# A change to a kernel

A Trainium2 kernel in raw Bass. Each change is traced through the code before it is run; then its result is given, and at the end why.

## The inputs

From the reference program:

~~~python
D_MODEL = 1024
BATCH = 1
SEQ = 2048
DEPTH = 1
MEM_LEN = 256
EPS = 1e-6
D_MIX = D_MODEL
RET_W = D_MIX // 4
RET_HEADS = 4
RET_HEAD_DIM = RET_W // RET_HEADS
RET_CHUNK = 128
ROPE_BASE = 10000.0
SSD_W = D_MIX // 2
SSD_HEAD_DIM = 64
SSD_HEADS = SSD_W // SSD_HEAD_DIM
SSD_GROUPS = 2
SSD_STATE = 128
SSD_CONV = 4
SSD_CHUNK = 128
SSD_XBC_W = SSD_W + 2 * SSD_GROUPS * SSD_STATE
S5_W = D_MIX - RET_W - SSD_W
S5_GROUP = 16
S5_GROUPS = S5_W // S5_GROUP
S5_STATE = 64
IN_SIZES = (RET_W, RET_W, RET_W, RET_W, SSD_W, SSD_XBC_W, SSD_HEADS, S5_W)
IN_COLS = RET_W * 4 + SSD_W + SSD_XBC_W + SSD_HEADS + S5_W
CROSS_HEADS = 4
CROSS_HEAD_DIM = D_MODEL // CROSS_HEADS
MOE_GROUPS = 4
EXPERTS_PER_GROUP = 8
N_EXPERTS = MOE_GROUPS * EXPERTS_PER_GROUP
TOP_K_INNER = 2
D_EXPERT = D_MODEL // 2
MOE_BLOCK = 128
kernel_name = "hybrid_ret_ssd_s5_hmoe"
F32 = jnp.float32
~~~

The reference program's inputs, by name, type and shape:

~~~text
x: float32 [1, 2048, 1024]
mem: float32 [1, 256, 1024]
norm_mix_g: float32 [1, 1024]
w_in: float32 [1, 1024, 2824]
ret_gn_g: float32 [1, 256]
ssd_conv_w: float32 [1, 4, 1024]
ssd_conv_b: float32 [1, 1024]
ssd_dt_bias: float32 [1, 8]
ssd_A_log: float32 [1, 8]
ssd_D: float32 [1, 8]
ssd_norm_g: float32 [1, 512]
s5_A_re: float32 [1, 16, 64]
s5_A_im: float32 [1, 16, 64]
s5_B_re: float32 [1, 16, 64, 16]
s5_B_im: float32 [1, 16, 64, 16]
s5_C_re: float32 [1, 16, 16, 64]
s5_C_im: float32 [1, 16, 16, 64]
s5_log_step: float32 [1, 16]
s5_D: float32 [1, 256]
s5_w_glu: float32 [1, 256, 256]
s5_b_glu: float32 [1, 256]
w_out: float32 [1, 1024, 1024]
norm_cross_g: float32 [1, 1024]
mem_norm_g: float32 [1024]
w_cq: float32 [1, 1024, 1024]
w_ck: float32 [1, 1024, 1024]
w_cv: float32 [1, 1024, 1024]
w_co: float32 [1, 1024, 1024]
norm_ffn_g: float32 [1, 1024]
w_route_group: float32 [1, 1024, 4]
b_route_group: float32 [1, 4]
w_route_expert: float32 [1, 1024, 32]
b_route_expert: float32 [1, 32]
w_gate: float32 [1, 32, 1024, 512]
w_up: float32 [1, 32, 1024, 512]
w_down: float32 [1, 32, 512, 1024]
norm_final_g: float32 [1024]
~~~

## The kernel

This version passes the check below. Parts that the changes do not touch are left out, as marked.

~~~python
from contextlib import ExitStack
import concourse.bass as bass
from concourse import mybir
import numpy as np
F32 = mybir.dt.float32
F16 = mybir.dt.float16
I32 = mybir.dt.int32
U32 = mybir.dt.uint32
ALU = mybir.AluOpType
ACT = mybir.ActivationFunctionType
AX = mybir.AxisListType
P = 128
D = 1024
KT = D // P
T = 2048
NCH = T // P
GC = 4
NG = NCH // GC
GT = GC * P
EPS = 1e-6
RH, RD = 4, 64
RW = RH * RD
SH, SP_, SN = 8, 64, 128
SW = SH * SP_
# ... lines 25 to 30 left out
NE, NGR, EPG, DE = 32, 4, 8, 512
NB = 2 * T // P + NE
USED_MIN = 2 * T // P
W_SCALE, N_SCALE = 2.0 ** 9, 2.0 ** 5
UNSCALE = 1.0 / (W_SCALE * N_SCALE)
K_ID, K_LE, K_GT, K_ONE, K_LT, K_IOTA = 0, 128, 256, 384, 512, 640
K_TOK = K_IOTA + P
K_GAM = K_TOK + NCH
K_HALF = K_GAM + 2 * RD
# ... lines 40 to 63 left out
def bc(ap, axis, n):
    a = ap.unsqueeze(axis)
    s = list(a.shape)
    s[axis] = n
    return a.to_broadcast(s)
# ... lines 69 to 79 left out
    def __init__(self, eng, sem, turn=0, per=0):
        self.eng, self.sem, self.turn, self.per, self.n = eng, sem, turn, per, 0
# ... lines 82 to 87 left out
def mixer_projections(nc, env, dram):
    x, w_in, cat, u_scr = dram["x"], dram["w_in"][0], dram["cat"], dram["u_scr"]
# ... lines 90 to 92 left out
    with ExitStack() as ctx:
        def sb(name, shape, dt=F32):
            return ctx.enter_context(nc.sbuf_tensor(name, shape, dt))
        held = []
        def sem(name):
            held.append(nc.alloc_semaphore(name))
            return held[-1]
        wi = sb("wi", [P, 2, KT, COLS], F16)
        cst = sb("cst_a", [P, K_IOTA])
        gam = sb("gam", [P, 2 * RD])
        nhalf = sb("nhalf", [P, 64])
# ... lines 104 to 112 left out
        ss = sb("ss_a", [P, GC])
        ms = sb("ms_a", [P, GC])
        rstd = sb("rstd_a", [P, GC])
# ... lines 116 to 130 left out
        Y = sb("Y", [P, GC, RW + SW])
# ... lines 132 to 143 left out
        junk = segin[:, :, :].rearrange("p h l -> p (h l)")
# ... lines 145 to 151 left out
        bank = [ctx.enter_context(nc.psum_tensor(f"bankA{i}", [P, 512], F32)) for i in range(8)]
# ... lines 153 to 156 left out
        c_ld, x_ld, r_ld = sem("consts_a_loaded"), sem("x_loaded"), sem("rope_loaded")
# ... lines 158 to 171 left out
        ctx.enter_context(nc.allow_non_contiguous_dma(reason="gains by rows, loaded once"))
        block = ctx.enter_context(nc.Block())
        @block.sync
        def _(sp):
            xv = x[0].rearrange("(g c p) d -> g p c d", c=GC, p=P)
# ... lines 177 to 327 left out
        def _(dve):
            def norm(g):
                dve.wait_ge(sq_done, g * GC + GC)
                dve.tensor_scalar(ms[:, :], ss[:, :], 1.0 / D, EPS, ALU.mult, ALU.add).then_inc(ms_done, 1)
                dve.wait_ge(rs_done, g + 1)
                for c in range(GC):
                    dve.tensor_scalar(xg[:, c, :], xg[:, c, :], rstd[:, c:c + 1], None, ALU.mult).then_inc(xs_done, 1)
# ... lines 335 to 454 left out
        def _(pe):
            pe.wait_ge(c_ld, 16 * 14)
            with pe.Fori(0, NG) as g:
# ... lines 458 to 495 left out
                for c in range(GC):
                    tok = slice(c * P, (c + 1) * P)
# ... lines 498 to 562 left out
GQ = 4
# ... lines 564 to 567 left out
def split_rows(pool, room, nearest, rest, steps, before, gain=None):
# ... lines 569 to 576 left out
class Memory:
    def __init__(self, dram, sb, sem, bank, keys_t, values, wq, rooms_v):
        self.dram, self.bank, self.keys_t, self.values, self.wq = dram, bank, keys_t, values, wq
        self.wk, self.wv = wq[:, :, :, :].rearrange("p h k n -> p (h k n)").bitcast(F32).rearrange("p (k n) -> p k n", k=KT), rooms_v
        self.mem, self.mT = sb("mem_t", [P, MT, D]), sb("mT", [P, KT, MEM])
        self.ident, self.nhalf, self.mem_gain, self.cross_gain = sb("cst_m", [P, P]), sb("nhalf_m", [P, MT]), sb("gm", [P, KT]), sb("g_cross", [P, KT])
        self.ss, self.ms, self.rs = sb("ss_m", [P, MT]), sb("ms_m", [P, MT]), sb("rs_m", [P, MT])
        self.junk = self.mT[:, :, :].rearrange("p a b -> p (a b)").rearrange("p (m d) -> p m d", m=MT)
        self.stage = [self.mem[:, :, :], self.junk]
        self.ld, self.k_ld, self.v_ld = sem("mem_loaded"), sem("w_ck_loaded"), sem("w_cv_loaded")
        self.sq, self.msd, self.rsd, self.xs = sem("mem_squares"), sem("mem_mean"), sem("mem_rstd"), sem("mem_scaled")
# ... lines 588 to 611 left out
    def norm(self, pool):
        pool.wait_ge(self.ld, 80)
        pool.wait_ge(self.sq, MT)
        pool.tensor_scalar(self.ms[:, :], self.ss[:, :], 1.0 / D, EPS, ALU.mult, ALU.add).then_inc(self.msd, 1)
        pool.wait_ge(self.msd, 1)
        pool.tensor_tensor(self.rs[:, :], self.ms[:, :], self.nhalf[:, :], ALU.pow).then_inc(self.rsd, 1)
        pool.wait_ge(self.rsd, 1)
        for m in range(MT):
            pool.tensor_scalar(self.mem[:, m, :], self.mem[:, m, :], self.rs[:, m:m + 1], None, ALU.mult).then_inc(self.xs, 1)
# ... lines 621 to 625 left out
    def squares(self, act):
        act.wait_ge(self.ld, 80)
        for m in range(MT):
            act.activation(self.junk[:, m, :], self.mem[:, m, :], ACT.Square, accum_out=self.ss[:, m:m + 1]).then_inc(self.sq, 1)
    def take_results(self, act):
# ... lines 631 to 637 left out
        for e in range(0, KT, 2):
            act.wait_ge(self.done, n + 1)
            act.activation(self.keys_t[:, e:e + 2, :], self.bank[n % M_BANKS][:, :].rearrange("p (a b) -> p a b", a=2), ACT.Copy).then_inc(self.taken, 1)
            n += 1
        for m in range(MT):
            for h in range(2):
                act.wait_ge(self.done, n + 1)
                act.activation(self.values[:, m, h * 512:(h + 1) * 512], self.bank[n % M_BANKS][:, :], ACT.Copy).then_inc(self.taken, 1)
# ... lines 646 to 679 left out
def s5_mixer(nc, env, dram, held, keys_t, values, wq):
    DT2 = env["s5_turn"]
    with ExitStack() as ctx:
        def sb(name, shape, dt=F32):
            return ctx.enter_context(nc.sbuf_tensor(name, shape, dt))
        def sem(name):
            return nc.alloc_semaphore(name)
        cst = sb("cst_b", [P, P])
# ... lines 688 to 721 left out
        bank = [ctx.enter_context(nc.psum_tensor(f"bankB{i}", [P, 512], F32)) for i in range(4)]
# ... lines 723 to 725 left out
        no_rows = sb("no_rows", [P, D])
        memory = Memory(dram, sb, sem, [vbank[:, i, :, :].rearrange("p k b -> p (k b)") for i in range(M_BANKS)], keys_t, values, wq, rooms_v)
        ld, u_ld = sem("s5_params_loaded"), sem("s5_u_loaded")
# ... lines 729 to 735 left out
        pre, gelu, gt_done, gt_taken, glu_done, glu_b, sig, s5_out, st = (
            sem("s5_plus_Du"), sem("s5_gelu"), sem("s5_gT_done"), sem("s5_gT_taken"), sem("s5_glu_done"),
            sem("s5_glu_bias"), sem("s5_sigmoid"), sem("s5_out"), sem("s5_stored"))
        y_clear = sem("ybuf_cleared")
        ctx.enter_context(nc.allow_non_contiguous_dma(reason="gains by rows, loaded once"))
        block = ctx.enter_context(nc.Block())
        @block.sync
        def _(sp):
# ... lines 744 to 751 left out
            sp.dma_start(step[:, :], dram["s5_log_step"][0].partition_broadcast(P)).then_inc(ld, 16)
            sp.dma_start(cst[:, :], dram["cst"][:, K_ID:K_ID + P]).then_inc(ld, 16)
            sp.dma_start(d_bc[:, :], dram["s5_D"][0].partition_broadcast(P)).then_inc(ld, 16)
            sp.dma_start(b_bc[:, :], dram["s5_b_glu"][0].partition_broadcast(P)).then_inc(ld, 16)
            sp.dma_start(wglu[:, :, :], dram["s5_w_glu"][0].rearrange("(k p) n -> p k n", p=P)).then_inc(ld, 16)
            memory.weight_loads(sp)
            for h in range(2):
# ... lines 759 to 766 stand in the diff
            sp.wait_ge(st, 32)
            sp.wait_ge(y_clear, 16)
        @block.gpsimd
        def _(pool):
            for h in held:
                pool.sem_clear(h)
            pool.memset(no_rows[:, :], 0.0).then_inc(zeroed, 1)
            pool.memset(BZ[:, :, :], 0.0).then_inc(zeroed, 1)
            pool.memset(CZ[:, :, :], 0.0).then_inc(zeroed, 1)
            memory.norm(pool)
            memory.split_queries(pool)
        @block.vector
        def _(dve):
            ch = Chain(dve, s1)
            tt, ts, stt = dve.tensor_tensor, dve.tensor_scalar, dve.scalar_tensor_tensor
            def do(f, *a):
                ch.post(f(*a))
                ch.wait()
# ... lines 785 to 890 left out
            with dve.Fori(0, S5G // GQ) as q:
# ... lines 892 to 898 left out
                def powers(o, pp, A, B, k):
                    oo = o.rearrange("p g (s c) -> p g s c", c=S5C)
                    for s, M in ((0, A), (1, B)):
                        dst = oo if s == 0 else t5[:, 0:GQ * k * S5C].rearrange("p (g s c) -> p g s c", g=GQ, s=k)
# ... lines 903 to 927 left out
                for h in range(2):
                    dst = Y5[:, h, :, bass.ds(q * GQ * S5C, GQ * S5C)].rearrange("p s (g c) -> p g s c", g=GQ)
# ... lines 930 to 950 left out
        def _(act):
# ... lines 952 to 983 left out
            for j in range(SBL + 1):
                if j < SBL:
# ... lines 986 to 988 left out
                    act.activation(BmT[:, j % 2, :, :], bank[2 + j % 2][:, :].rearrange("p (a b) -> p a b", a=4), ACT.Copy).then_inc(gt_taken, 1)
# ... lines 990 to 1064 left out
def cross_and_router(nc, env, dram, KT_, V_, wq, logits):
    with ExitStack() as ctx:
        def sb(name, shape, dt=F32):
            return ctx.enter_context(nc.sbuf_tensor(name, shape, dt))
        sem = nc.alloc_semaphore
# ... lines 1070 to 1074 left out
        nhalf = sb("nhalf_c", [P, GC])
        C = sb("cat_t", [P, GC, D])
        X = sb("Xc", [P, GC, D])
        H = sb("Hc", [P, GC, D])
# ... lines 1079 to 1086 left out
        ss, ms, rs = sb("ss_c", [P, 2, GC]), sb("ms_c", [P, 2, GC]), sb("rs_c", [P, 2, GC])
        nm, sm = sb("nm", [P, GC, CH]), sb("sm", [P, GC, CH])
        bank = [ctx.enter_context(nc.psum_tensor(f"bankC{i}", [P, 512], F32)) for i in range(8)]
        ld, w_ld, cat_ld, h_ld = sem("c_consts_loaded"), sem("w_out_rest_loaded"), sem("cat_loaded"), sem("x_res_loaded")
        tr, tr_taken = sem("transposes_done"), sem("transposes_taken")
        res, res_taken = sem("residual_products"), sem("residual_added")
        sq, msd, rsd, xs = sem("c_squares"), sem("c_mean"), sem("c_rstd"), sem("c_scaled")
# ... lines 1094 to 1104 left out
        DVE_TURN = env["dve_c"]
        ctx.enter_context(nc.allow_non_contiguous_dma(reason="gains by rows, loaded once"))
# ... lines 1107 to 1109 left out
            return b[:, :].rearrange("p (a n) -> p a n", a=4)
        def scores(c, j):
            return bank[4 * (1 - c % 2) + j]
# ... lines 1113 to 1120 stand in the diff
            sp.dma_start(wr[:, :, 0:NGR], dram["w_route_group"][0].rearrange("(k p) n -> p k n", p=P)).then_inc(ld, 16)
            sp.dma_start(wr[:, :, NGR:], dram["w_route_expert"][0].rearrange("(k p) n -> p k n", p=P)).then_inc(ld, 16)
            sp.dma_start(br[:, 0:NGR], dram["b_route_group"][0].partition_broadcast(P)).then_inc(ld, 16)
            sp.dma_start(br[:, NGR:], dram["b_route_expert"][0].partition_broadcast(P)).then_inc(ld, 16)
# ... lines 1125 to 1130 left out
            sp.dma_start(H[:, :, :], xv[0]).then_inc(h_ld, 16)
# ... lines 1132 to 1137 left out
            def gains(g):
                sp.wait_ge(od, g * KT + KT)
                sp.dma_start(gf, dram["norm_ffn_g"][0].rearrange("(k n) -> k n", k=KT).partition_broadcast(P)).then_inc(gf_ld, 16)
            with sp.Fori(0, NG - 1) as g:
                sp.wait_ge(tr, g * 3 * KT + KT)
                sp.dma_start(C[:, :, :], cv[bass.ds(g + 1, 1)].squeeze(0)).then_inc(cat_ld, 16)
                gains(g)
                sp.wait_ge(xs, g * 2 * GC + 2 * GC)
                sp.dma_start(nv[bass.ds(g, 1)].squeeze(0), X[:, :, :]).then_inc(x_st, 16)
                sp.dma_start(hv[bass.ds(g, 1)].squeeze(0), H[:, :, :]).then_inc(h_st, 16)
                sp.wait_ge(h_st, g * 16 + 16)
                sp.dma_start(H[:, :, :], xv[bass.ds(g + 1, 1)].squeeze(0)).then_inc(h_ld, 16)
            gains(NG - 1)
            sp.wait_ge(xs, NG * 2 * GC)
            sp.dma_start(nv[NG - 1], X[:, :, :]).then_inc(x_st, 16)
            sp.dma_start(hv[NG - 1], H[:, :, :]).then_inc(h_st, 16)
# ... lines 1154 to 1156 left out
        def _(pool):
            pool.wait_ge(ld, 16 * 6)
            def rstd(g, i):
                for c in range(GC):
                    pool.wait_ge(msd, g * 2 * GC + i * GC + c + 1)
                    pool.tensor_tensor(rs[:, i, c:c + 1], ms[:, i, c:c + 1], nhalf[:, 0:1], ALU.pow).then_inc(rsd, 1)
# ... lines 1163 to 1171 left out
        def _(act):
            act.wait_ge(ld, 16 * 6)
            for n in range(KS // 2):
                act.wait_ge(wo_ld[n % 2], n // 2 * 16 + 16)
                act.activation(wo_s[:, 0, 2 * n:2 * n + 2, :], o_rooms[n % 2], ACT.Copy, scale=W_SCALE).then_inc(wo_hi, 1)
            with act.Fori(0, NG) as g:
# ... lines 1178 to 1187 left out
                for i, (A, scale) in enumerate(((A1s[0], N_SCALE), (A1, 1.0))):
                    for c in range(GC):
# ... lines 1190 to 1192 left out
                        act.wait_ge(sq, g * 2 * GC + i * GC + c)
                        act.activation(Pm[:, 0, :, :].rearrange("p h m -> p (h m)"), H[:, c, :], ACT.Square, accum_out=ss[:, i, c:c + 1]).then_inc(sq, 1)
                    for m in range(2 * GC):
                        act.wait_ge(tr, g * 3 * KT + (i + 1) * KT + m + 1)
                        act.activation(turned(A, m), quarters(bank[n % 4]), ACT.Copy, scale=scale).then_inc(tr_taken, 1)
# ... lines 1198 to 1200 left out
                    for e in range(KT):
                        act.wait_ge(qd, g * KT + e + 1)
                        act.activation(A2[:, e, :], bank[n % 4][:, :], ACT.Copy, scale=UNSCALE).then_inc(q_taken, 1)
                        n += 1
                    def take_pt(c):
                        for j in range(2):
                            act.wait_ge(pt, g * 2 * GC + 2 * c + j + 1)
                            act.activation(A1[:, 4 * j:4 * j + 4, c * P:(c + 1) * P], bank[6 + j][:, :].rearrange("p (a b) -> p a b", a=4), ACT.Copy).then_inc(pt_taken, 1)
                    for c in range(GC):
                        for j in range(2):
# ... lines 1211 to 1213 left out
                            for k in range(2):
                                h = 2 * j + k
                                act.activation(Pm[:, c % 2, h, :], scores(c, j)[:, k * MEM:(k + 1) * MEM], ACT.Exp,
                                               bias=nm[:, c, h:h + 1], scale=CD ** -0.5, accum_out=sm[:, c, h:h + 1]).then_inc(p_exp, 1)
# ... lines 1218 to 1220 left out
                    for e in range(KT):
                        act.wait_ge(od, g * KT + e + 1)
                        act.activation(A2s[0][:, e, :], bank[n % 4][:, :], ACT.Copy, scale=O_SCALE).then_inc(o_taken, 1)
                        n += 1
        @block.vector
        def _(dve):
            dve.wait_ge(ld, 16 * 6)
            for n in range(KS // 2):
                dve.wait_ge(wo_hi, n + 1)
                dve.scalar_tensor_tensor(wo_s[:, 1, 2 * n:2 * n + 2, :], o_rooms[n % 2], W_SCALE, wo_s[:, 0, 2 * n:2 * n + 2, :], ALU.mult, ALU.subtract).then_inc(wo_lo, 1)
            with dve.Fori(0, NG) as g:
                ch = Chain(dve, dve_c, g, DVE_TURN)
                def residual(i):
                    for c in range(GC):
                        for j in range(2):
                            dve.wait_ge(res, g * 4 * GC + i * 2 * GC + 2 * c + j + 1)
                            hh = H[:, c, j * 512:(j + 1) * 512]
                            dve.scalar_tensor_tensor(hh, bank[4 + j][:, :], 1.0 / (W_SCALE * O_SCALE), hh, ALU.mult, ALU.add).then_inc(res_taken, 1)
# ... lines 1239 to 1245 left out
                def mean(i, c):
                    dve.wait_ge(sq, g * 2 * GC + i * GC + c + 1)
                    dve.tensor_scalar(ms[:, i, c:c + 1], ss[:, i, c:c + 1], 1.0 / D, EPS, ALU.mult, ALU.add).then_inc(msd, 1)
                def scale(i, c):
                    dve.wait_ge(rsd, g * 2 * GC + i * GC + c + 1)
                    if i == 0:
                        dve.tensor_scalar(X[:, c, :], H[:, c, :], rs[:, i, c:c + 1], None, ALU.mult).then_inc(xs, 1)
                    else:
# ... lines 1254 to 1256 left out
                        dve.scalar_tensor_tensor(x_, h_, rs[:, i, c:c + 1], gf, ALU.mult, ALU.mult).then_inc(xs, 1)
                def rest(m):
                    dve.wait_ge(tr_taken, g * 3 * KT + KT + m + 1)
                    dve.scalar_tensor_tensor(turned(A1s[1], m), quarters(bank[m % 4]), N_SCALE, turned(A1s[0], m), ALU.mult, ALU.subtract).then_inc(hn_lo, 1)
                for m in range(2 * GC):
                    a = KS - 4 if m % 2 else 4
                    dve.wait_ge(tr_taken, g * 3 * KT + m + 1)
                    dve.scalar_tensor_tensor(turned(A1s[1], m)[:, 0:a, :], quarters(bank[m % 4])[:, 0:a, :], O_SCALE, turned(A1s[0], m)[:, 0:a, :], ALU.mult, ALU.subtract).then_inc(cat_lo, 1)
                dve.wait_ge(h_ld, g * 16 + 16)
# ... lines 1266 to 1270 left out
                def probs(c):
# ... lines 1272 to 1274 left out
                    dve.tensor_tensor(Pm[:, c % 2, :, :], Pm[:, c % 2, :, :], bc(sm[:, c, :], 2, MEM), ALU.mult).then_inc(p_ready, 1)
# ... lines 1276 to 1285 left out
                for e in range(KT):
                    dve.wait_ge(o_taken, g * KT + e + 1)
                    dve.scalar_tensor_tensor(A2s[1][:, e, :], bank[e % 4][:, :], O_SCALE, A2s[0][:, e, :], ALU.mult, ALU.subtract).then_inc(o_lo, 1)
# ... lines 1289 to 1291 left out
                dve.tensor_tensor(o, bank[6][:, 0:GC * (NGR + NE)].rearrange("p (c n) -> p c n", c=GC), bc(br[:, :], 1, GC), ALU.add).then_inc(rt_taken, 1)
# ... lines 1293 to 1380 left out
                        a = c * (NGR + NE)
                        ins = pe.matmul(bank[6][:, a:a + NGR + NE], A1[:, kt, c * P:(c + 1) * P], wr[:, kt, :], start=(kt == 0), stop=(kt == KT - 1))
                ins.then_inc(rt, 1)
# ... lines 1384 to 1396 stand in the diff
        sem = nc.alloc_semaphore
        cst = sb("cst_r", [P, K_GAM])
        G4, O4 = sb("G4", [P, NCH, NGR]), sb("O4", [P, NCH, NGR])
        t4 = sb("t4", [P, NCH, NGR])
        e32 = sb("e32", [P, NCH, NGR, EPG])
        E8, t8, m8, O8 = (sb(n, [P, NCH, EPG]) for n in ("E8", "t8", "m8", "O8"))
        c1 = sb("c1", [P, 8, NCH])
        oh = sb("oh", [P, 2, NCH, NE])
        pos = sb("pos", [P, NCH, NE])
        both, before, cum, again = (sb(n, [P, NE, NCH]) for n in ("both", "before", "cum", "again"))
        nblk, start, end, used, rank, eq, t32 = (sb(n, [P, NE]) for n in ("nblk", "start", "end", "used", "rank", "eq", "t32"))
        cols, turns = sb("cols", [P, 6]), sb("turns_f", [P, 1])
        c_expert, c_u, c_block, c_split, c_more, c_half = (cols[:, i:i + 1] for i in range(6))
        bank = [ctx.enter_context(nc.psum_tensor(f"bankR{i}", [P, 512], F32)) for i in range(2)]
        ld, s, a_s, cnt, marks = sem("r_consts"), sem("route_steps"), sem("route_exp"), sem("counts_done"), sem("pairs_marked_r")
# ... lines 1412 to 1419 left out
        def _(sp):
            sp.dma_start(cst[:, :], dram["cst"][:, 0:K_GAM]).then_inc(ld, 16)
        @block.scalar
        def _(act):
            act.wait_ge(s, env["r_marks"][0])
            act.activation(t4[:, :, :], G4[:, :, :], ACT.Exp).then_inc(a_s, 1)
            act.wait_ge(s, env["r_marks"][1])
            act.activation(E8[:, :, :], t8[:, :, :], ACT.Exp).then_inc(a_s, 1)
        @block.vector
        def _(dve):
# ... lines 1430 to 1436 left out
            def do(f, *a):
                ch.post(f(*a))
                ch.wait()
            def first(o, x, m, n, idx, t):
                iota = bc(cst[:, K_IOTA:K_IOTA + n], 1, NCH)
# ... lines 1442 to 1472 left out
            iota = bc(cst[:, K_IOTA:K_IOTA + NE], 1, NCH)
# ... lines 1474 to 1479 left out
            tt(before[:, :, :], cum[:, :, :], both[:, :, :], ALU.subtract).then_inc(marks, 1)
# ... lines 1481 to 1504 left out
            do(tt, c_half, c_half, c_u, ALU.subtract)
            do(ts, c_half, c_half, 2.0, None, ALU.add)
            tt(c_split, c_split, c_half, ALU.mult).then_inc(marks, 1)
            do(ts, turns[:, :], end[:, NE - 1:NE], 1.0 / HB, -0.5 - 0.25, ALU.mult, ALU.add)
            do(ts, turns[:, :], turns[:, :], WHOLE, None, ALU.add)
            do(ts, turns[:, :], turns[:, :], -WHOLE, float(MAX_TURNS), ALU.add, ALU.min)
            do(dve.tensor_copy, plan[:, PL_TURNS:PL_TURNS + 1], turns[0:1, :])
            do(ts, plan[:, PL_MORE:PL_MORE + 1], rank[0:1, NE - 1:NE], -2.0, None, ALU.add)
            dve.wait_ge(cnt, 2)
            do(dve.tensor_copy, plan[:, 0:PL_TURNS], bank[1][0:1, 2 * NE:2 * NE + PL_TURNS])
            do(ts, start[:, :], start[:, :], float(P), None, ALU.mult)
            do(tt, pos[:, :, :], bank[0][:, :].rearrange("p (e c) -> p c e", c=NCH), bc(start[:, :], 1, NCH), ALU.add)
# ... lines 1517 to 1523 stand in the diff
            pe.wait_ge(ld, 16)
            pe.wait_ge(marks, 1)
            pe.matmul(bank[0][:, :], lt, flat(both), start=True, stop=False)
            pe.wait_ge(marks, 2)
            pe.matmul(bank[0][:, :], ones, flat(before), start=False, stop=True)
            pe.matmul(bank[1][:, 0:NE], ones, cum[:, :, NCH - 1], start=True, stop=True).then_inc(cnt, 1)
            pe.wait_ge(marks, 3)
# ... lines 1531 to 1537 stand in the diff
            return ctx.enter_context(nc.sbuf_tensor(name, shape, dt))
        sem = nc.alloc_semaphore
        wg, wu, wd = sb("wg", [P, SLOTS, 2, KT, DE], F16), sb("wu", [P, SLOTS, 2, KT, DE], F16), sb("wd", [P, SLOTS, 2, FT, D], F16)
# ... lines 1541 to 1543 left out
        xr = [sb(f"xr{i}", [P, D]) for i in range(HB)]
        xT = [sb(f"xT{i}", [P, 2, KT, P], F16) for i in range(HB)]
        sg = [sb(f"sg{i}", [P, DE]) for i in range(HB)]
# ... lines 1547 to 1555 stand in the diff
        hi_gu, lo_gu, hi_dn, lo_dn = sem("gate_up_nearest"), sem("gate_up_rest"), sem("down_nearest"), sem("down_rest")
        x_ld = [sem(f"rows_gathered{i}") for i in range(HB)]
# ... lines 1558 to 1565 stand in the diff
            return eng.value_load(plan[0:1, PL_TURNS:PL_TURNS + 1], min_val=MIN_TURNS, max_val=MAX_TURNS)
        def expert_of(eng, b):
            return eng.value_load(plan[0:1, bass.ds(PL_BLOCK + b, 1)], min_val=0, max_val=NE - 1)
# ... lines 1569 to 1571 left out
        def place(p, slot, part):
            _, w, k, a = pieces[p]
            return w[:, slot, part, k:k + a, :]
        def following(eng, b, split):
            v = expert_of(eng, b) + 1
            code = eng.value_load(plan[0:1, bass.ds(PL_SPLIT + b, 1)], min_val=0, max_val=SLOTS)
# ... lines 1578 to 1582 left out
        def _(sp):
            def load(p, e):
                name, _, k, a = pieces[p]
                rows = dram[name][0].rearrange("e (k p) f -> e p k f", p=P)
                sp.dma_start(room(p), rows[bass.ds(e, 1)].squeeze(0)[:, k:k + a, :]).then_inc(w_ld[p], 16)
# ... lines 1588 to 1599 left out
            sp.dma_start(iota[:, :], dram["cst"][:, K_IOTA:K_IOTA + P]).then_inc(ld, 16)
            sp.dma_start(tok[:, :], dram["cst"][:, K_TOK:K_TOK + NCH]).then_inc(ld, 16)
            sp.dma_start(ident[:, :], dram["cst"][:, K_ID:K_ID + P]).then_inc(ld, 16)
# ... lines 1603 to 1605 left out
            for i in range(HB):
                sp.wait_ge(x_ld[i], 16)
# ... lines 1608 to 1610 left out
            more = sp.value_load(plan[0:1, PL_MORE:PL_MORE + 1], min_val=0, max_val=NE - 2)
            with sp.Fori(2, NE) as v:
                with sp.If(v < more + 2):
                    gate_up_rows(v)
                    down_rows(v - 1)
            down_rows(more + 1)
# ... lines 1617 to 1633 stand in the diff
            with eng.Fori(0, MAX_TURNS) as t, eng.If(t < used):
                step(t * HB + 1, 1, t)
                step(t * HB + 2, 0, t + 1)
            last(used * HB + 1, used)
# ... lines 1638 to 1644 stand in the diff
                act.activation(place(p, slot, 0), room(p), ACT.Copy, scale=W_SCALE).then_inc(done, 1)
            def gates_(b):
# ... lines 1647 to 1663 left out
            def silu(b, i):
                act.wait_ge(hr, b)
                act.wait_ge(gd, b + 1)
                act.activation(sg[i][:, :], bank[2][:, :], ACT.Silu, scale=1.0 / (W_SCALE * X_SCALE)).then_inc(sil, 1)
            def take_x(b, i):
                for j in range(2):
                    act.wait_ge(xt, b * 2 + j + 1)
                    act.activation(xT[i][:, 0, 4 * j:4 * j + 4, :], bank[j][:, :].rearrange("p (k n) -> p k n", k=4), ACT.Copy, scale=X_SCALE).then_inc(x_hi, 1)
# ... lines 1672 to 1685 stand in the diff
                take_x(0, 0)
                for p in DN:
                    nearest(p, 0, 0)
                silu(0, 0)
# ... lines 1690 to 1695 stand in the diff
                following(act, b, ups_(b))
# ... lines 1697 to 1711 stand in the diff
            dve.wait_ge(ld, 48)
            ch = Chain(dve, lists)
            def do(f, *a):
                ch.post(f(*a))
                ch.wait()
            places = destf[:, :, :].rearrange("p k c -> p (k c)")
            pairs = 2 * NCH
            do(dve.tensor_scalar, blk[:, :], places, 1.0 / P, 0.5 / P - 0.5, ALU.mult, ALU.add)
# ... lines 1720 to 1733 stand in the diff
                dve.scalar_tensor_tensor(place(p, slot, 1), room(p), W_SCALE, place(p, slot, 0), ALU.mult, ALU.subtract).then_inc(done, 1)
            def gate_up_rest(slot, v):
# ... lines 1736 to 1738 left out
                for p in DN:
                    rest(p, slot, v)
            def product(b, i):
                dve.wait_ge(sil, b + 1)
                dve.wait_ge(ud, b + 1)
                dve.scalar_tensor_tensor(sg[i][:, :], bank[3][:, :], 1.0 / (W_SCALE * X_SCALE), sg[i][:, :], ALU.mult, ALU.mult).then_inc(hr, 1)
            def x_rest(b, i):
                for j in range(2):
                    dve.wait_ge(x_hi, b * 2 + j + 1)
                    dve.scalar_tensor_tensor(xT[i][:, 1, 4 * j:4 * j + 4, :], bank[j][:, :].rearrange("p (k n) -> p k n", k=4), X_SCALE,
                                             xT[i][:, 0, 4 * j:4 * j + 4, :], ALU.mult, ALU.subtract).then_inc(x_lo, 1)
            def h_rest(b, i):
                dve.wait_ge(h_hi, b + 1)
                dve.scalar_tensor_tensor(hT[i][:, 1, :, :], bank[4][:, :].rearrange("p (k n) -> p k n", k=FT), H_SCALE, hT[i][:, 0, :, :], ALU.mult, ALU.subtract).then_inc(h_lo, 1)
# ... lines 1753 to 1772 left out
        def _(pe):
            pe.wait_ge(ld, 48)
# ... lines 1775 to 1781 stand in the diff
                pe.wait_ge(x_hi, b * 2)
                pe.wait_ge(x_lo, b * 2)
                for j in range(2):
                    for n in range(4):
                        kt = 4 * j + n
                        ins = pe.transpose(bank[j][:, n * P:(n + 1) * P], xr[i][:, kt * P:(kt + 1) * P], ident[:, :])
                    ins.then_inc(xt, 1)
            def turn_h(b, i):
                pe.wait_ge(hr, b + 1)
# ... lines 1791 to 1810 left out
            def down(b, i):
                def products_of(slot, u):
# ... lines 1813 to 1815 left out
                    pe.wait_ge(y_t, b * 2)
# ... lines 1817 to 1829 left out
            def last(b, k):
                by_slot(b, gate_up(b, 1))
                turn_h(b - 1, 0)
                by_slot(b - 1, down(b - 1, 0))
# ... lines 1834 to 1916 stand in the diff
    with ExitStack() as ctx:
        def sb(name, shape, dt=F32):
            return ctx.enter_context(nc.sbuf_tensor(name, shape, dt))
        logits = sb("logits", [P, NCH, NGR + NE])
        with ExitStack() as kept:
            keys_t = kept.enter_context(nc.sbuf_tensor("keysT", [P, KT, MEM], F32))
            values = kept.enter_context(nc.sbuf_tensor("values", [P, MT, D], F32))
            wq = kept.enter_context(nc.sbuf_tensor("w_cq_t", [P, 2, KT, D], F16))
# ... lines 1925 to 1935 stand in the diff
        "b_route_group", "w_route_expert", "b_route_expert", "w_gate", "w_up", "w_down", "norm_final_g"]
_SCRATCH = {"cat": (T, D), "u_scr": (T, S5W), "h_scr": (T, D), "xn_scr": (T, D), "ybuf": (ROWS, D)}
def kernel(**inputs):
# ... lines 1939 to 1942 left out
    sent = {name: inputs[name] for name in _INS} | {"cst": table, "rope": rope}
    arrays, dram = {}, {}
# ... lines 1945 to 1947 left out
        dram[name] = nc.dram_tensor(f"in_{name}", a.shape, mybir.dt.from_np(a.dtype), kind="ExternalInput").ap()
    for name, shape in _SCRATCH.items():
        dram[name] = nc.dram_tensor(f"scratch_{name}", shape, F32, kind="Internal").ap()
# ... lines 1951 to 1954 left out
~~~

## The check

Each version is built for the chip and then run in the instruction-level simulator with its race detector on. The run must end, and the outputs must be finite and agree with the reference within bounds. A version can fail by a data race, a semaphore race, a deadlock, NaN or inf, wrong values, a read of memory that it has not written, or a refusal by the build. The simulator fills memory that was never written with NaN and refuses most reads of bytes that still belong to an earlier tile.

## Change 1, to the kernel above

~~~diff
--- before.py
+++ after.py
@@ -759,8 +759,7 @@
                 sp.dma_start(U[:, h, :, :], dram["u_scr"].rearrange("(h b t) c -> h b t c", h=2, t=SBL)[h]).then_inc(u_ld, 16)
             memory.query_loads(sp)
             sp.wait_ge(zeroed, 3)
-            spare = dram["ybuf"].rearrange("(b p) d -> p b d", p=P)[:, USED_MIN:, :]
-            sp.dma_start(spare, bc(no_rows[:, :], 1, NB - USED_MIN)).then_inc(y_clear, 16)
+            sp.dma_start(dram["ybuf"][T:, :], no_rows[:, :]).then_inc(y_clear, 16)
             for h in range(2):
                 sp.wait_ge(s5_out, 4 * h + 4)
                 sp.dma_start(dram["cat"].rearrange("(h b t) d -> h b t d", h=2, t=SBL)[h, :, :, RW + SW:], Y5[:, h, :, :]).then_inc(st, 16)
@@ -1113,8 +1112,8 @@
         block = ctx.enter_context(nc.Block())
         @block.sync
         def _(sp):
-            xv, cv, hv, nv = (dram[k].rearrange("(g c p) d -> g p c d", c=GC, p=P) if k != "x" else
-                              dram[k][0].rearrange("(g c p) d -> g p c d", c=GC, p=P) for k in ("x", "cat", "h_scr", "xn_scr"))
+            xv, cv, hv, nv = (dram[k][0:T, :].rearrange("(g c p) d -> g p c d", c=GC, p=P) if k != "x" else
+                              dram[k][0].rearrange("(g c p) d -> g p c d", c=GC, p=P) for k in ("x", "cat", "ybuf", "xn_scr"))
             sp.dma_start(C[:, :, :], cv[0]).then_inc(cat_ld, 16)
             sp.dma_start(ident[:, :], dram["cst"][:, K_ID:K_ID + P]).then_inc(ld, 16)
             sp.dma_start(nhalf[:, :], dram["cst"][:, K_HALF:K_HALF + GC]).then_inc(ld, 16)
@@ -1384,13 +1383,14 @@
 WHOLE = 12582912.0
 HB = 2
 SLOTS = 2
-ROWS = NB * P
+ROWS = T + P
 WHOLE = 12582912.0
 MAX_TURNS = NB // HB - 1
 MIN_TURNS = (USED_MIN - 1) // HB
 PL_BLOCK, PL_SPLIT, PL_EXPERT, PL_TURNS, PL_MORE, PL_END = np.cumsum([0, NB, NB, NE, 1, 1]).tolist()
-X_SCALE, H_SCALE = 2.0 ** 2, 2.0 ** -3
-def route(nc, env, dram, logits, gates, dest, destf, plan):
+X_SCALE, H_SCALE, G_SCALE = 2.0 ** 2, 2.0 ** -3, 2.0 ** 14
+LISTED = 18
+def route(nc, env, dram, logits, gates, destf, plan):
     with ExitStack() as ctx:
         def sb(name, shape, dt=F32):
             return ctx.enter_context(nc.sbuf_tensor(name, shape, dt))
@@ -1517,7 +1517,6 @@
             for k in range(2):
                 do(tt, oh[:, k, :, :], pos[:, :, :], oh[:, k, :, :], ALU.mult)
                 do(red, destf[:, k, :], oh[:, k, :, :], AX.X, ALU.add)
-            do(dve.tensor_copy, dest[:, :, :], destf[:, :, :])
             assert tuple(seen) == env["r_marks"], seen
         @block.tensor
         def _(pe):
@@ -1531,7 +1530,7 @@
             for c, n, at in ((c_block, NB, PL_BLOCK), (c_split, NB, PL_SPLIT), (c_expert, NE, PL_EXPERT)):
                 ins = pe.transpose(bank[1][0:1, 2 * NE + at:2 * NE + at + n], c[0:n, :], cst[0:n, K_ID:K_ID + n])
             ins.then_inc(cnt, 1)
-def experts(nc, env, dram, destf, plan):
+def experts(nc, env, dram, gates, destf, plan):
     FT = DE // P
     with ExitStack() as ctx:
         def sb(name, shape, dt=F32):
@@ -1547,9 +1546,11 @@
         hT = [sb(f"hT{i}", [P, 2, FT, P], F16) for i in range(HB)]
         y = [sb(f"y{i}", [P, D]) for i in range(HB)]
         ident, iota, tok = sb("cst_e", [P, P]), sb("iota_e", [P, P]), sb("tok_e", [P, NCH])
-        in_blk, at_row = sb("in_block", [P, 2 * NCH, NB]), sb("at_row", [P, 2 * NCH, P])
+        in_blk, at_row = sb("in_block", [P, 2 * NCH, 4, NB], F16), sb("at_row", [P, 2 * NCH, P], F16)
         blk, off = sb("blk", [P, 2 * NCH]), sb("off", [P, 2 * NCH])
-        rows_of = sb("rows_of", [P, NB], U32)
+        rows_from, rows_to = sb("rows_from", [P, NB], U32), sb("rows_to", [P, NB], U32)
+        part, left = sb("gate_parts", [P, 3, 2 * NCH], F16), sb("gate_left", [P, 2 * NCH])
+        row_f, pad_f, gate_of = sb("row_f", [P, NB]), sb("pad_f", [P, NB]), sb("gate_of", [P, NB])
         bank = [ctx.enter_context(nc.psum_tensor(f"bankE{i}", [P, 512], F32)) for i in range(8)]
         ld = sem("e_consts")
         w_ld = [sem(f"w_rows_loaded{p}") for p in range(6)]
@@ -1558,8 +1559,7 @@
         lists, marked, listed, rows_ok = sem("list_steps"), sem("pairs_marked"), sem("rows_listed"), sem("rows_known")
         xt, x_hi, x_lo, gd, ud, sil, hr, ht, h_hi, h_lo, yd, y_t = (sem(n) for n in (
             "xT_done", "xT_nearest", "xT_rest", "gate_done", "up_done", "silu_done_e", "h_ready", "hT_done", "hT_nearest", "hT_rest", "down_done", "y_taken"))
-        y_st = [sem(f"y_stored{i}") for i in range(HB)]
-        y_end = sem("last_y_stored")
+        y_st = [sem(f"y_added{i}") for i in range(HB)]
         NT = NB // HB
         block = ctx.enter_context(nc.Block())
         def turns_used(eng):
@@ -1617,17 +1617,35 @@
         @block.gpsimd
         def _(pool):
             used = turns_used(pool)
-            pool.wait_ge(rows_ok, 1)
+            pool.wait_ge(rows_ok, 2)
             def gather(b):
                 if b >= HB:
                     pool.wait_ge(xt, 2 * (b - HB) + 2)
-                pool.indirect_dma_start(xr[b % HB][:, :], None, dram["xn_scr"], bass.IndirectOffsetOnAxis(ap=rows_of[:, b:b + 1], axis=0)).then_inc(x_ld[b % HB], 16)
-            for b in range(USED_MIN):
-                gather(b)
-            for t in range(USED_MIN // HB, NT):
-                with pool.If(used + 1 > t):
-                    for i in range(HB):
-                        gather(HB * t + i)
+                pool.indirect_dma_start(xr[b % HB][:, :], None, dram["xn_scr"], bass.IndirectOffsetOnAxis(ap=rows_from[:, b:b + 1], axis=0)).then_inc(x_ld[b % HB], 16)
+            def add(b):
+                if b:
+                    pool.wait_ge(y_st[(b - 1) % HB], (b - 1) // HB * 16 + 16)
+                pool.wait_ge(y_t, b * 2 + 2)
+                pool.indirect_dma_start(dram["ybuf"], bass.IndirectOffsetOnAxis(ap=rows_to[:, b:b + 1], axis=0), y[b % HB][:, :], None,
+                                        compute_op=ALU.add).then_inc(y_st[b % HB], 16)
+            LATE = 2
+            for t in range(NT + LATE):
+                if t < USED_MIN // HB:
+                    gather(HB * t)
+                    gather(HB * t + 1)
+                elif t < NT:
+                    with pool.If(used + 1 > t):
+                        gather(HB * t)
+                        gather(HB * t + 1)
+                if LATE <= t < USED_MIN // HB + LATE:
+                    add(HB * (t - LATE))
+                    add(HB * (t - LATE) + 1)
+                elif t >= LATE:
+                    with pool.If(used + 1 > t - LATE):
+                        add(HB * (t - LATE))
+                        add(HB * (t - LATE) + 1)
+            for i in range(HB):
+                pool.wait_ge(y_st[i], used * 16 + 16)
         def steps(eng, first, step, last):
             used = turns_used(eng)
             first()
@@ -1638,7 +1656,6 @@
         @block.scalar
         def _(act):
             act.wait_ge(ld, 48)
-            yb = dram["ybuf"].rearrange("(b p) d -> b p d", p=P)
             def nearest(p, slot, v):
                 act.wait_ge(w_ld[p], v * 16 + 16)
                 done = hi_gu if p in GU else hi_dn
@@ -1672,14 +1689,11 @@
             def take_h(b, i):
                 act.wait_ge(ht, b + 1)
                 act.activation(hT[i][:, 0, :, :], bank[4][:, :].rearrange("p (k n) -> p k n", k=FT), ACT.Copy, scale=H_SCALE).then_inc(h_hi, 1)
-            def store(b, i, k, stored=None):
+            def take_y(b, i, k):
                 act.wait_ge(y_st[i], k * 16)
                 for j in range(2):
                     act.wait_ge(yd, b * 2 + j + 1)
-                    act.activation(y[i][:, j * 512:(j + 1) * 512], bank[5 + j][:, :], ACT.Copy, scale=1.0 / (W_SCALE * H_SCALE)).then_inc(y_t, 1)
-                dst = yb[bass.ds(b, 1)].squeeze(0)
-                act.wait_ge(y_t, b * 2 + 2)
-                act.dma_start(dst, y[i][:, :]).then_inc(stored or y_st[i], 16)
+                    act.activation(y[i][:, j * 512:(j + 1) * 512], bank[5 + j][:, :], ACT.Copy, scale=gate_of[:, bass.ds(b, 1)]).then_inc(y_t, 1)
             def first():
                 for p in GU:
                     nearest(p, 0, 0)
@@ -1690,6 +1704,7 @@
                 for p in GU:
                     nearest(p, 1, 1)
                 take_x(1, 1)
+                act.wait_ge(rows_ok, 3)
             def step(b, i, k):
                 following(act, b, gates_(b))
                 silu(b, i)
@@ -1697,15 +1712,14 @@
                 take_h(b - 1, 1 - i)
                 take_x(b + 1, 1 - i)
                 following(act, b - 1, downs_(b - 1))
-                store(b - 1, 1 - i, k if i else k - 1)
+                take_y(b - 1, 1 - i, k if i else k - 1)
             def last(b, k):
                 silu(b, 1)
                 take_h(b - 1, 0)
                 following(act, b - 1, downs_(b - 1))
-                store(b - 1, 0, k, y_end)
+                take_y(b - 1, 0, k)
                 take_h(b, 1)
-                store(b, 1, k, y_end)
-                act.wait_ge(y_end, 32)
+                take_y(b, 1, k)
             steps(act, first, step, last)
         @block.vector
         def _(dve):
@@ -1720,14 +1734,31 @@
             do(dve.tensor_scalar, blk[:, :], blk[:, :], WHOLE, None, ALU.add)
             do(dve.tensor_scalar, blk[:, :], blk[:, :], -WHOLE, None, ALU.add)
             do(dve.scalar_tensor_tensor, off[:, :], blk[:, :], -float(P), places, ALU.mult, ALU.add)
-            do(dve.tensor_tensor, in_blk[:, :, :], bc(iota[:, 0:NB], 1, pairs), bc(blk[:, :], 2, NB), ALU.is_equal)
+            do(dve.tensor_tensor, in_blk[:, :, 3, :], bc(iota[:, 0:NB], 1, pairs), bc(blk[:, :], 2, NB), ALU.is_equal)
             for k in range(2):
                 kk = slice(k * NCH, (k + 1) * NCH)
-                do(dve.tensor_tensor, in_blk[:, kk, :], in_blk[:, kk, :], bc(tok[:, :], 2, NB), ALU.mult)
+                do(dve.scalar_tensor_tensor, in_blk[:, kk, 0, :], bc(tok[:, :], 2, NB), -float(T), in_blk[:, kk, 3, :], ALU.add, ALU.mult)
             for q in range(0, pairs, 8):
                 dve.tensor_tensor(at_row[:, q:q + 8, :], bc(iota[:, :], 1, 8), bc(off[:, q:q + 8], 2, P), ALU.is_equal).then_inc(marked, 1)
+            do(dve.tensor_scalar, left[:, :], gates[:, :, :].rearrange("p k c -> p (k c)"), G_SCALE, None, ALU.mult)
+            for n in range(3):
+                do(dve.tensor_copy, part[:, n, :], left[:, :])
+                if n < 2:
+                    do(dve.tensor_tensor, left[:, :], left[:, :], part[:, n, :], ALU.subtract)
             dve.wait_ge(listed, 1)
-            dve.tensor_copy(rows_of[:, :], bank[7][:, 0:NB]).then_inc(rows_ok, 1)
+            do(dve.tensor_scalar, pad_f[:, :], bank[7][:, 0:NB], 0.0, tok[:, 0:1], ALU.is_equal, ALU.mult)
+            do(dve.scalar_tensor_tensor, row_f[:, :], bank[7][:, 0:NB], float(T), pad_f[:, :], ALU.add, ALU.add)
+            dve.tensor_scalar(rows_from[:, :], row_f[:, :], float(T - 1), None, ALU.min).then_inc(rows_ok, 1)
+            dve.tensor_copy(rows_to[:, :], row_f[:, :]).then_inc(rows_ok, 1)
+            for n in range(2):
+                do(dve.tensor_tensor, in_blk[:, :, 1 + n, :], in_blk[:, :, 3, :], bc(part[:, n, :], 2, NB), ALU.mult)
+            do(dve.tensor_tensor, in_blk[:, :, 3, :], in_blk[:, :, 3, :], bc(part[:, 2, :], 2, NB), ALU.mult)
+            assert ch.n == LISTED, ch.n
+            dve.wait_ge(listed, 2)
+            unscale = 1.0 / (G_SCALE * W_SCALE * H_SCALE)
+            do(dve.tensor_scalar, gate_of[:, :], bank[7][:, NB:2 * NB], unscale, None, ALU.mult)
+            do(dve.scalar_tensor_tensor, gate_of[:, :], bank[7][:, 2 * NB:3 * NB], unscale, gate_of[:, :], ALU.mult, ALU.add)
+            dve.scalar_tensor_tensor(gate_of[:, :], bank[7][:, 3 * NB:4 * NB], unscale, gate_of[:, :], ALU.mult, ALU.add).then_inc(rows_ok, 1)
             def rest(p, slot, v):
                 done, before, n = (lo_gu, hi_gu, v * 4 + p + 1) if p in GU else (lo_dn, hi_dn, v * 2 + p - 3)
                 dve.wait_ge(before, n)
@@ -1775,7 +1806,11 @@
             for q in range(2 * NCH):
                 if q % 8 == 0:
                     pe.wait_ge(marked, q // 8 + 1)
-                ins = pe.matmul(bank[7][:, 0:NB], at_row[:, q, :], in_blk[:, q, :], start=(q == 0), stop=(q == 2 * NCH - 1))
+                ins = pe.matmul(bank[7][:, 0:NB], at_row[:, q, :], in_blk[:, q, 0, :], start=(q == 0), stop=(q == 2 * NCH - 1))
+            ins.then_inc(listed, 1)
+            pe.wait_ge(lists, LISTED)
+            for q in range(2 * NCH):
+                ins = pe.matmul(bank[7][:, NB:4 * NB], at_row[:, q, :], in_blk[:, q, 1:, :], start=(q == 0), stop=(q == 2 * NCH - 1))
             ins.then_inc(listed, 1)
             def turn_x(b, i, k):
                 pe.wait_ge(x_ld[i], k * 16 + 16)
@@ -1834,83 +1869,58 @@
                 turn_h(b, 1)
                 by_slot(b, down(b, 1))
             steps(pe, first, step, last)
-def combine(nc, env, dram, gates, dest):
+def finish(nc, dram):
     with ExitStack() as ctx:
         def sb(name, shape, dt=F32):
             return ctx.enter_context(nc.sbuf_tensor(name, shape, dt))
         sem = nc.alloc_semaphore
-        R = 4
-        NTR = NCH // R
-        H = [sb(f"hf{i}", [P, D]) for i in range(R)]
-        Y = [[sb(f"yf{k}{i}", [P, D]) for i in range(R)] for k in range(2)]
+        H = [sb(f"hf{c}", [P, D]) for c in range(NCH)]
         junk = sb("junk_f", [P, D])
         gb = sb("g_final", [P, D])
-        nhalf = sb("nhalf_f", [P, 2])
-        ss, ms, rs = (sb(n, [P, R]) for n in ("ss_f", "ms_f", "rs_f"))
-        ld = sem("f_consts")
-        h_ld, y_ld, st = ([sem(f"{n}{i}") for i in range(R)] for n in ("h_in", "y_in", "out_stored"))
-        add1, add2, sq, msd, rsd, fin = (sem(n) for n in ("added_one", "added_two", "f_squares", "f_mean", "f_rstd", "f_ready"))
+        nhalf = sb("nhalf_f", [P, 1])
+        ss, ms, rs = (sb(n, [P, NCH]) for n in ("ss_f", "ms_f", "rs_f"))
+        ld, st = sem("f_consts"), sem("out_stored")
+        h_ld = [sem(f"h_in{c}") for c in range(NCH)]
+        sq, msd, rsd, fin = (sem(n) for n in ("f_squares", "f_mean", "f_rstd", "f_ready"))
         block = ctx.enter_context(nc.Block())
         @block.sync
         def _(sp):
-            hv = dram["h_scr"].rearrange("(t i p) d -> t i p d", i=R, p=P)
-            ov = dram["out"][0].rearrange("(t i p) d -> t i p d", i=R, p=P)
-            sp.dma_start(nhalf[:, :], dram["cst"][:, K_HALF:K_HALF + 2]).then_inc(ld, 16)
-            sp.dma_start(gb[:, :], dram["norm_final_g"].partition_broadcast(P)).then_inc(ld, 16)
-            for i in range(R):
-                sp.dma_start(H[i][:, :], hv[0, i]).then_inc(h_ld[i], 16)
-            with sp.Fori(0, NTR - 1) as t:
-                for i in range(R):
-                    sp.wait_ge(fin, t * R + i + 1)
-                    sp.dma_start(ov[bass.ds(t, 1)].squeeze(0)[i], H[i][:, :]).then_inc(st[i], 16)
-                for i in range(R):
-                    sp.wait_ge(st[i], t * 16 + 16)
-                    sp.dma_start(H[i][:, :], hv[bass.ds(t + 1, 1)].squeeze(0)[i]).then_inc(h_ld[i], 16)
-            for i in range(R):
-                sp.wait_ge(fin, (NTR - 1) * R + i + 1)
-                sp.dma_start(ov[NTR - 1, i], H[i][:, :]).then_inc(st[i], 16)
-            for i in range(R):
-                sp.wait_ge(st[i], 16 * NTR)
+            hv = dram["ybuf"][0:T, :].rearrange("(c p) d -> c p d", p=P)
+            ov = dram["out"][0].rearrange("(c p) d -> c p d", p=P)
+            for c in range(NCH):
+                sp.dma_start(H[c][:, :], hv[c]).then_inc(h_ld[c], 16)
+                if c == 0:
+                    sp.dma_start(nhalf[:, :], dram["cst"][:, K_HALF:K_HALF + 1]).then_inc(ld, 16)
+                    sp.dma_start(gb[:, :], dram["norm_final_g"].partition_broadcast(P)).then_inc(ld, 16)
+            for c in range(NCH):
+                sp.wait_ge(fin, c + 1)
+                sp.dma_start(ov[c], H[c][:, :]).then_inc(st, 16)
+            sp.wait_ge(st, 16 * NCH)
         @block.gpsimd
         def _(pool):
             pool.wait_ge(ld, 32)
-            def rstd(c):
+            for c in range(NCH):
                 pool.wait_ge(msd, c + 1)
-                pool.tensor_tensor(rs[:, c % R:c % R + 1], ms[:, c % R:c % R + 1], nhalf[:, 0:1], ALU.pow).then_inc(rsd, 1)
-            for c in range(NCH):
-                if c >= R:
-                    rstd(c - R)
-                    pool.wait_ge(add2, c - R + 1)
-                for k in range(2):
-                    pool.indirect_dma_start(Y[k][c % R][:, :], None, dram["ybuf"], bass.IndirectOffsetOnAxis(ap=dest[:, k, c:c + 1], axis=0)).then_inc(y_ld[c % R], 16)
-            for c in range(NCH - R, NCH):
-                rstd(c)
+                pool.tensor_tensor(rs[:, c:c + 1], ms[:, c:c + 1], nhalf[:, 0:1], ALU.pow).then_inc(rsd, 1)
         @block.scalar
         def _(act):
-            with act.Fori(0, NTR) as t:
-                for i in range(R):
-                    act.wait_ge(add2, t * R + i + 1)
-                    act.wait_ge(sq, t * R + i)
-                    act.activation(junk[:, :], H[i][:, :], ACT.Square, accum_out=ss[:, i:i + 1]).then_inc(sq, 1)
+            for c in range(NCH):
+                act.wait_ge(h_ld[c], 16)
+                if c:
+                    act.wait_ge(sq, c)
+                act.activation(junk[:, :], H[c][:, :], ACT.Square, accum_out=ss[:, c:c + 1]).then_inc(sq, 1)
         @block.vector
         def _(dve):
             dve.wait_ge(ld, 32)
-            with dve.Fori(0, NTR) as t:
-                def norm(i):
-                    dve.wait_ge(sq, t * R + i + 1)
-                    dve.tensor_scalar(ms[:, i:i + 1], ss[:, i:i + 1], 1.0 / D, EPS, ALU.mult, ALU.add).then_inc(msd, 1)
-                    dve.wait_ge(rsd, t * R + i + 1)
-                    dve.scalar_tensor_tensor(H[i][:, :], H[i][:, :], rs[:, i:i + 1], gb[:, :], ALU.mult, ALU.mult).then_inc(fin, 1)
-                for i in range(R):
-                    dve.wait_ge(h_ld[i], t * 16 + 16)
-                    dve.wait_ge(y_ld[i], t * 32 + 32)
-                    g = [gates[:, k, bass.ds(t * R + i, 1)] for k in range(2)]
-                    dve.scalar_tensor_tensor(H[i][:, :], Y[0][i][:, :], g[0], H[i][:, :], ALU.mult, ALU.add).then_inc(add1, 1)
-                    dve.wait_ge(add1, t * R + i + 1)
-                    dve.scalar_tensor_tensor(H[i][:, :], Y[1][i][:, :], g[1], H[i][:, :], ALU.mult, ALU.add).then_inc(add2, 1)
-                    if i:
-                        norm(i - 1)
-                norm(R - 1)
+            def norm(c):
+                dve.wait_ge(rsd, c + 1)
+                dve.scalar_tensor_tensor(H[c][:, :], H[c][:, :], rs[:, c:c + 1], gb[:, :], ALU.mult, ALU.mult).then_inc(fin, 1)
+            for c in range(NCH):
+                dve.wait_ge(sq, c + 1)
+                dve.tensor_scalar(ms[:, c:c + 1], ss[:, c:c + 1], 1.0 / D, EPS, ALU.mult, ALU.add).then_inc(msd, 1)
+                if c:
+                    norm(c - 1)
+            norm(NCH - 1)
 def program(nc, dram):
     env = {"dve_a": 91, "s5_turn": 32, "s5_marks": (4, 13), "dve_c": 12, "r_marks": (6, 13)}
     held = mixer_projections(nc, env, dram)
@@ -1925,11 +1935,11 @@
             s5_mixer(nc, env, dram, held, keys_t, values, wq)
             nc.extend_free_semaphores([s.num for s in held])
             cross_and_router(nc, env, dram, keys_t, values, wq, logits)
-        gates, dest, destf = sb("gates", [P, 2, NCH]), sb("dest", [P, 2, NCH], U32), sb("destf", [P, 2, NCH])
+        gates, destf = sb("gates", [P, 2, NCH]), sb("destf", [P, 2, NCH])
         plan = sb("plan", [1, PL_END], I32)
-        route(nc, env, dram, logits, gates, dest, destf, plan)
-        experts(nc, env, dram, destf, plan)
-        combine(nc, env, dram, gates, dest)
+        route(nc, env, dram, logits, gates, destf, plan)
+        experts(nc, env, dram, gates, destf, plan)
+        finish(nc, dram)
 _INS = ["x", "mem", "norm_mix_g", "w_in", "ret_gn_g", "ssd_conv_w", "ssd_conv_b", "ssd_dt_bias", "ssd_A_log", "ssd_D",
         "ssd_norm_g", "s5_A_re", "s5_A_im", "s5_B_re", "s5_B_im", "s5_C_re", "s5_C_im", "s5_log_step", "s5_D", "s5_w_glu",
         "s5_b_glu", "w_out", "norm_cross_g", "mem_norm_g", "w_cq", "w_ck", "w_cv", "w_co", "norm_ffn_g", "w_route_group",
~~~

### Trace

1. The hunks, in order.
- s5 `sync`: the padding clear becomes one DMA, `no_rows` [128, 1024] to `ybuf[T:, :]`, on `y_clear`.
- cross: `hv` points at `ybuf[0:T]` instead of `h_scr`.
- Constants: `ROWS = T + P` = 2176, `G_SCALE`, `LISTED = 18`.
- route: `dest` and its copy go.
- experts allocations: `in_blk` [P,32,4,64] F16, `at_row` F16, and `rows_from`, `rows_to`, `part`, `left`, `row_f`, `pad_f`, `gate_of`. `y_end` goes.
- Pool: gathers interleaved with accumulating scatters on `y_st`.
- ACT: `store` becomes `take_y` with a pointer scale, and waits `rows_ok` 3.
- DVE: lists, gate parts, `rows_ok` 1 to 3.
- PE: a second matmul group in bank 7, columns 64:256.
- `combine` becomes `finish`, with 16 H tiles; the calls in `program` follow.

2. ybuf set-up. ybuf has 2176 rows and `[T:, :]` is 128 of them, matching `no_rows`. The DMA follows `sp.wait_ge(zeroed, 3)` and is covered by `sp.wait_ge(y_clear, 16)`. Rows 0:2048 receive H through `hv[...]`. In the loop the reuse of H waits on `h_st`; the closing waits of that block are in lines 1154 to 1156, left out, and the change does not touch them. `cat` and `xn_scr` have exactly T rows, so `[0:T, :]` is the identity.

3. Does `LISTED` agree with the chain? The `do` calls: blk three (1 to 3), off 4, in_blk slot 3 is 5, the k loop 6 and 7, left 8, then copy, subtract, copy, subtract, copy 9 to 13, pad_f 14, row_f 15, two products 16 and 17, the last product 18. The assert holds and PE's `wait_ge(lists, 18)` can be met. Step 14 needs `listed` 1, which PE raises before waiting on `lists`, so there is no cycle.

4. Bank 7. The page on PSUM in the Trainium skill says two engines may not touch one bank and quadrant together, even at other columns. DVE reads columns 0:64 in steps 14 and 15, and PE begins the second group only after lists 18, which is later. DVE reads columns 64:256 after `listed` 2, and no printed later matmul uses bank 7. The second group's `start=True` clears bits over the bank, not data, and the first group has been consumed by then. The printed reads and writes do not meet.

5. Operands of the groups. Group one reads `in_blk[:, q, 0, :]`, written at steps 6 and 7 before the `marked` increments. Group two reads slots 1 to 3, all written by step 18. `in_blk[:, q, 1:, :]` is [128, 3, 64] against an output of [128, 192]: 192 elements on each side, one contiguous run. Whether the builder wants equal ranks is not shown, so this stays a small build risk. 192 columns fit in one bank, and both operands are F16.

6. Row numbers. Slot 0 holds (token − 2048) × mark, integers from −2048 to −1, exact in F16. An empty place sums to 0, so `pad_f` becomes `tok[:, 0:1]`. Column 0 holds p if the table numbers tokens as c·128+p, as the old gather implies, giving `row_f` = 2048 + p. A real place gives its token and pad 0, since t − 2048 is never 0. `rows_from` is clipped to 2047, a finite row. `rows_to` stays below 2176.

7. Gates. `left` is at most 16384 if gates are at most 1, inside F16 range. Three parts of 11 bits carry the fp32 value closely. One mark per place selects each product and PSUM adds in fp32. unscale = 2^-14·2^-9·2^3 removes the same factor as the old scale and G_SCALE. A padding place has gate 0. `gates` and `destf` share the p, k, c order, and gates come from the route block. `gate_of` has its last update counted as `rows_ok` 3, which ACT awaits in `first()` before any `take_y`.

8. `rows_ok` counts. Pool waits for 2, raised by `rows_from` and `rows_to` on one engine in queue order. The third increment comes later from the same engine. No other engine adds to it.

9. Repeated destinations. The DMA page of the Trainium skill warns that an index repeated in one scatter loses addends. A block serves one expert and a token's two experts differ, so tokens within a block are distinct. Padding rows are 2048+p, one per partition. Between DMAs, add(b) waits for add(b−1): add(1) on y_st[0] ≥ 16, add(2) on y_st[1] ≥ 16, add(31) on y_st[0] ≥ 256. So no two read-modify-writes overlap, and each semaphore has one DMA in flight.

10. Can Pool's order deadlock? t=0: gathers 0, 1. t=1: gathers 2, 3 after xt 2 and 4. t=2: gather 4 needs xt 6 (block 2, turned for step 1's `take_x`), gather 5 needs xt 8 (block 3, step 2); then add 0 and add 1 need y_t 2 and 4, from steps 1 and 2. The first ACT wait on an add is step 3's take_y(2,0,1), y_st[0] ≥ 16; steps 1 and 2 use k = 0. So PE and ACT reach xt 8 without any add. Middle, t=10: gather 21 needs block 19 turned in step 18; add 16 follows. ACT needs add 16 only for take_y(18) in step 19. In step 18 it needs add 15, issued at t=9. The pattern holds.

11. Ends. With used = 15: gathers up to t=15, adds unconditional for t 2 to 17, that is blocks 0 to 31. With used = 31: adds at t up to 33 cover blocks 62 and 63. Final wait used·16+16: 256 or 512, equal to used+1 adds per buffer. The last `take_y(b, 1, used)` needs add 2·used − 1, issued at t = used+1 with no further gather ahead. The removed `y_end` loses no protection, as Pool waits for every add.

12. y buffers. take_y(2t, 0, t) and take_y(2t+1, 1, t) wait until the same buffer's earlier scatter has landed. Pool waits y_t 2b+2, both halves. PE's `wait_ge(y_t, b * 2)` keeps its meaning. The pointer scale is fp32 [P,1] at index at most 63, and ACTIVATE takes a per-partition scale; the removed code indexed gates by `bass.ds` on DVE likewise.

13. Space in experts. in_blk grows 8192 to 16384 bytes and at_row shrinks 16384 to 8192. The rest adds 256+192+128+768 = 1344, less 128 for dest. Weights 98304, xr, xT, y 24576, sg and hT 8192, constants 1088, marks 24576, small tiles 1600, outer 3208 give 161544. Six rooms of 8192, if lines 1541 to 1543 hold those, make 210696 with tight packing, under about 212,800. Close, and not fully shown.

14. finish. H is 65536 bytes. ACT waits h_ld[c] and sq c before reusing junk. DVE waits sq c+1, writes ms and increments msd; Pool raises rsd; norm(c) waits rsd c+1 and scales H[c] after ACT has read it. SP stores after fin c+1; `st` is awaited only at its full 256. norm(15) closes the chain. `nhalf` is now a [128,1] column load with no non-contiguous permission around it; the old one had two columns. The Trainium skill does not say whether the builder objects. Semaphores rise by about two, total not visible.

15. Weighing. No race, hang or wrong value follows from the printed lines. The riskiest new access is the accumulating scatter to ybuf, closed by `pool.wait_ge(y_st[(b - 1) % HB], ...)` and the distinct rows of step 9. What remains is a refusal by the build over space, the 3-D moving operand or the one-column load. The forecast is a pass.

Verdict before the run: it passes the check (chance of passing: 77 in 100).

### Result

The version was refused by the build.

~~~text
ValueError: Your last dimension for in_cst ap.ap=[[976, 128]] isn't contiguous! This results in O(n) DMAs for 1 element each. Fix or silence with `dma_start(..., allow_slow_non_contiguous=True)` or `with nc.allow_non_contiguous_dma(reason=...)`, which add [1, 1] padding
  line 1962, in kernel: program(nc, dram)
  line 1942, in program: finish(nc, dram)
  line 1886, in finish: @block.sync
  line 1893, in _: sp.dma_start(nhalf[:, :], dram["cst"][:, K_HALF:K_HALF + 1]).then_inc(ld, 16)
~~~

## Trying a fix

Step 14 named this one-column `nhalf` load. `[[976, 128]]` is `cst` read at one fp32 per row, 128 rows, pitch 976. `K_HALF + 1` set it off. Loading two adjacent columns, as the removed `combine` did, restores a contiguous last dimension without silencing the check.

~~~diff
--- before.py
+++ after.py
@@ -1878,5 +1878,5 @@
         junk = sb("junk_f", [P, D])
         gb = sb("g_final", [P, D])
-        nhalf = sb("nhalf_f", [P, 1])
+        nhalf = sb("nhalf_f", [P, 2])
         ss, ms, rs = (sb(n, [P, NCH]) for n in ("ss_f", "ms_f", "rs_f"))
         ld, st = sem("f_consts"), sem("out_stored")
@@ -1891,5 +1891,5 @@
                 sp.dma_start(H[c][:, :], hv[c]).then_inc(h_ld[c], 16)
                 if c == 0:
-                    sp.dma_start(nhalf[:, :], dram["cst"][:, K_HALF:K_HALF + 1]).then_inc(ld, 16)
+                    sp.dma_start(nhalf[:, :], dram["cst"][:, K_HALF:K_HALF + 2]).then_inc(ld, 16)
                     sp.dma_start(gb[:, :], dram["norm_final_g"].partition_broadcast(P)).then_inc(ld, 16)
             for c in range(NCH):
~~~

The load becomes 128 runs of two fp32 values, the form that passed in `combine`, and Pool still reads only `nhalf[:, 0:1]`. `ld` still reaches 32 and the tile grows by four bytes. Tracing had already reached `finish`, so its allocations and the earlier blocks were accepted. A fault in later lowering or in the run could still be hidden, chiefly in the accumulating scatter, the pointer scale or the numbers; a pass is more likely. Chance of passing: 80 in 100.

The patched version passed the check.

The pass confirms that the two-column load meets the build's rule, and that no second fault stood behind it in this check; the patched version was not run on a chip. The patch cures the fault without a waiver. It gives up only four bytes per partition for an unread second column; no overlap and no other part of the change is lost. The load still takes one short run per row, 128 in all, as the refused one did; the second value makes the last dimension contiguous, which is what the build asks, and changes nothing that Pool reads.

## Why change 1 failed

The deciding rule comes from the build's refusal: in a raw Bass kernel like this one, a strided last dimension in a DMA's access pattern is refused unless the kernel allows it. The DMA page of the Trainium skill gives the cost behind it: a strided last dimension becomes one descriptor per element. Before the change, `combine` met the rule by its two-column width, without entering `allow_non_contiguous_dma`.

On a chip. The build refuses this version, so no program exists and nothing reaches a chip.

The trace in hindsight. Step 14 reached the exact place, "`nhalf` is now a [128,1] column load with no non-contiguous permission around it", and left it open as a doubt. It did not form the pattern: one column of a wide table leaves only a row-stride dimension. The printed code gave signs: `combine` loaded `K_HALF:K_HALF + 2` while reading one column, and other blocks enter `nc.allow_non_contiguous_dma`. Step 14 also did not use the warning about a strided last dimension, which would have made the doubt heavier. Step 15 then ranked the load beside two weaker doubts and forecast a pass.

Step 13 puts the small tiles at 1600 bytes; `blk` and `off` 256, the two row tables 512, `part` and `left` 320, and the three fp32 tiles 768 make 1856. The sums become 161800 and 210952, still under about 212,800 on its assumption about the rooms. The patched version passed with the tiles of `experts` and the `in_blk[:, q, 1:, :]` operand unchanged, so neither of those two doubts was a fault.

To carry over. When a change alters a DRAM slice in `dma_start`, for example by narrowing it to one column, write out the access pattern without its size-1 dimensions. If the remaining last step is greater than 1, the last dimension is not contiguous: look for `allow_non_contiguous_dma` in force at that call, or `allow_slow_non_contiguous=True` on the call itself.
